# A change to a kernel

A Trainium2 kernel in raw Bass. Each change is traced through the code before it is run; then its result is given, and at the end why.

## The inputs

From the reference program:

~~~python
D_MODEL = 1024
BATCH = 1
SEQ = 1024
DEPTH = 1
N_HEADS = 8
N_KV_HEADS = 2
HEAD_DIM = 64
ATTN_WIDTH = N_HEADS * HEAD_DIM
CONV_CH = D_MODEL - ATTN_WIDTH
N_IDX_HEADS = 8
IDX_DIM = 64
TOPK_MAX = 256
CONV_K = 31
D_FF = 4 * D_MODEL
ROPE_THETA = 500000.0
Q_BLOCK = 128
EPS = 1e-6
SPLITS = (ATTN_WIDTH, N_KV_HEADS * HEAD_DIM, N_KV_HEADS * HEAD_DIM,
          N_IDX_HEADS * IDX_DIM, IDX_DIM, N_IDX_HEADS, 2 * CONV_CH)
D_IN = ATTN_WIDTH + 4 * N_KV_HEADS * HEAD_DIM // 2 + N_IDX_HEADS * IDX_DIM + IDX_DIM + N_IDX_HEADS + 2 * CONV_CH
CHUNK = 64
MIX_WIDTH = D_MODEL
POOL_WIDTH = D_MODEL // 2
POOL_GROUPS = 4
POOL_GROUP_DIM = POOL_WIDTH // POOL_GROUPS
POOL_WINDOWS = (2, 4, 8, 16)
GDN_WIDTH = MIX_WIDTH - POOL_WIDTH
GDN_HEADS = 4
GDN_HEAD_DIM = GDN_WIDTH // GDN_HEADS
CONV_WIDTH = 4
D_FF_2 = 4 * D_MODEL
IN_WIDTH = POOL_WIDTH + 4 * GDN_WIDTH + 2 * GDN_HEADS
_drawn_inputs = setup_inputs
def setup_inputs(seed=0):
    out = dict(first_inputs(seed))
    for name, value in second_inputs(seed + 1).items():
        if name != "x":
            out[name + "_2"] = value
    return out
def setup_inputs(seed=0):
    import zlib
    import numpy as np
    out = dict(_drawn_inputs(seed))
    spreads = {}
    factors = {'b_ada': 3.071,
     'g_mix': 8.0,
     'conv_b': 30.944,
     'conv_norm_g': 23.09,
     'conv_norm_b': 43.07,
     'g_mlp': 5.419,
     'norm_mix_2': 3.5,
     'gdn_norm_2': 22.654,
     'norm_mlp_2': 11.621,
     'norm_final_2': 7.854,
     'pool_scale_2': 3.428}
    for name, (base, spread) in spreads.items():
        noise = np.random.default_rng([zlib.crc32(name.encode()), seed]).standard_normal(out[name].shape)
        drawn = base * np.exp(spread * noise) if base else spread * noise
        out[name] = __import__('jax').numpy.asarray(drawn.astype(out[name].dtype))
    for name, factor in factors.items():
        out[name] = (out[name] * factor).astype(out[name].dtype)
    return out
~~~

## The kernel

This version passes the check below. Parts that the changes do not touch are left out, as marked.

~~~python
import math
from contextlib import ExitStack
import numpy as np
import concourse.bass as bass
from concourse import mybir
ACT = mybir.ActivationFunctionType
ALU = mybir.AluOpType
F32 = mybir.dt.float32
F32R = mybir.dt.float32r
BF16 = mybir.dt.bfloat16
I32 = mybir.dt.int32
I16 = mybir.dt.int16
U16 = mybir.dt.uint16
S = 1024
D = 1024
KT = 8
# ... lines 17 to 47 left out
class Queue:
    def __init__(self, sem):
        self.sem = sem
        self.ops = []
# ... lines 52 to 58 stand in the diff
class Slot:
    def __init__(self, sem):
        self.sem = sem
# ... lines 62 to 66 left out
        self.last = [[] for _ in range(n)]
    def take(self):
        while not self.idle:
            yield lambda: self.idle
        k = min(self.idle, key=lambda k: ended(self.last[k]))
        self.idle.remove(k)
        return k
    def give(self, k, *last):
        self.last[k] = flat(last)
        self.idle.append(k)
def ended(after):
# ... lines 78 to 84 stand in the diff
            live.remove(t)
    def start(t):
# ... lines 87 to 105 stand in the diff
    out = []
    for a in after:
        if a is None:
            continue
        if isinstance(a, list) or (isinstance(a, tuple) and isinstance(a[0], (list, tuple))):
            out += flat(a)
        else:
            out.append(a)
    return out
def program(nc, A, out, dump=None):
    ctx = ExitStack()
    with ctx:
        sem = lambda name: ctx.enter_context(nc.semaphore(name))
        PE, AC, DV, PO, SP = (Queue(sem(n)) for n in ("s_pe", "s_act", "s_dve", "s_pool", "s_sp"))
        base = (nc.sbuf_base + 31) // 32 * 32
        KB = 1024
        def at(name, kb, shape, dt=F32):
            return nc.alloc_sbuf_tensor_at(name, shape, dt, offset=base + int(kb * KB))
        ps = ctx.enter_context(nc.psum_tensor("ps", [128, 4096], F32))
        def size(a):
            return math.prod(a.shape[1:])
        def small_type(a):
# ... lines 128 to 134 stand in the diff
                return q.put(lambda e: e.tensor_scalar(o, i, s1, None, op0), flat(after), us)
            return q.put(lambda e: e.tensor_scalar(o, i, s1, s2, op0, op1), flat(after), us)
        def tt(q, o, a, b, op, *after):
            us = 0.06 + size(o) * (0.165 if op == ALU.pow else 0.00225 if q is PO else 0.00105)
            return q.put(lambda e: e.tensor_tensor(o, a, b, op), flat(after), us)
        def stt(q, o, a, s, b, op0, op1, *after):
            return q.put(lambda e: e.scalar_tensor_tensor(out=o, in0=a, scalar=s, in1=b, op0=op0, op1=op1), flat(after),
                         0.06 + 0.00105 * size(o))
        def ttr(q, o, a, b, init, op0, op1, acc, *after):
            return q.put(lambda e: e.tensor_tensor_reduce(o, a, b, 1.0, init, op0, op1, acc), flat(after), 0.1 + 0.00105 * size(o))
        def cp(q, o, i, *after):
            return q.put(lambda e: e.tensor_copy(o, i), flat(after), 0.06 + 0.00105 * size(o))
        def act(o, i, f, *after, **kw):
            us = 0.2 + 0.00075 * size(o) + (0.2 if "accum_out" in kw else 0.0)
            return AC.put(lambda e: e.activation(o, i, f, **kw), flat(after), us)
        def mm(o, w, x, start, stop, *after):
            us = max(size(x), 64) * (0.00042 if x.dtype == F32R else 0.00168)
            return PE.put(lambda e: e.matmul(o, w, x, start=start, stop=stop), flat(after), us)
        def tr(o, i, idn, *after):
# ... lines 154 to 160 stand in the diff
        bus = [0.0]
        def memset(q, o, v, *after):
            return q.put(lambda e: e.memset(o, v), flat(after), 0.06 + 0.0003 * size(o))
        def bank(b, n=1):
            return ps[:, 512 * b:512 * (b + n)]
        vec = at("vec", 0, [128, NVEC])
        cst = at("cst", 1.25, [128, CST2_AT])
        ones = at("ones", 3, [128, 128])
        small = at("small", 3.5, [128, 256])
        WRAW, WHL, HH, Z = 5, 13, 45, 109
        raw = [at(f"raw{i}", WRAW + 4 * i, [128, 8, 128]) for i in range(2)]
        whl = [at(f"whl{i}", WHL + 8 * i, [128, 2, 8, 128], F32R) for i in range(4)]
        Hhi = at("Hhi", HH, [128, 8, 1024], F32R)
        Hlo = at("Hlo", HH + 32, [128, 8, 1024], F32R)
        def v(name, j=0, n=1):
            a = VEC[name][0] + j
            return vec[:, a:a + n]
        def c(name):
            a, n = CST[name]
            return cst[:, a:a + n]
        small_at = [0]
        def sm(n):
            a = small_at[0]
            small_at[0] += n
            assert small_at[0] <= 256
            return small[:, a:a + n]
        ident = c("ident")
        mod = sm(48)
        d_vec, d_cst, d_c, d_pos = (Slot(sem(n)) for n in ("d_vec", "d_cst", "d_c", "d_pos"))
        d_x = [Slot(sem(f"d_x{i}")) for i in range(8)]
        d_ada = [Slot(sem(f"d_ada{i}")) for i in range(4)]
        d_raw = [Slot(sem(f"d_raw{i}")) for i in range(2)]
        d_out = Slot(sem("d_out"))
        pairs = Buffers(4)
        class Weights:
            def __init__(self):
                self.n = len(STREAM)
                self.loaded = []
                self.split = []
# ... lines 200 to 205 stand in the diff
                if N_P2 <= i < N_O2:
# ... lines 207 to 213 stand in the diff
                for i in range(len(self.split), min(n, self.n)):
# ... lines 215 to 223 left out
            def get(self, i):
                s = whl[self.slot(i)]
                return s[:, 0], s[:, 1], self.split[i]
            def free(self, i, tok):
                self.freed[i] = tok
        W = Weights()
# ... lines 230 to 248 left out
        def gemm(*args):
            return finish(gemm_steps(*args))
# ... lines 251 to 267 left out
        X = at("X", Z, [128, 8, 1024])
        xn = [at(f"xn{i}", Z + 33 + 4 * i, [128, 1024]) for i in range(2)]
        bc0 = at("bc0", Z + 41, [128, 1024])
# ... lines 271 to 287 stand in the diff
        def columns(o, src, first, last, *after, blocks=range(8)):
            tok = None
            for n, b in enumerate(blocks):
                tok = mm(o[:, 128 * n:128 * (n + 1)], src[:, 128 * b:128 * (b + 1)], ones[:, :],
                         first and n % 4 == 0, last and n % 4 == 3, *(after if n == 0 else []))
            return tok
# ... lines 294 to 305 stand in the diff
        ada_in = {}
        t_mod = {}
        def load_ada(j):
            s = ada_n[0] % 4
            ada_n[0] += 1
            ada_in[j] = (ada[s], s, dma(ada[s][:, :], A["ada"][j], d_ada[s], ada_free[s]))
        def modulation(j, silu_c, *after):
            buf, s, t = ada_in[j]
# ... lines 314 to 366 stand in the diff
        a1 = ts(DV, ang[:, :], ang[:, :], LIM, -LIM, ALU.min, ALU.max, a1)
# ... lines 368 to 371 left out
        qi = at("qi", Z, [128, 4, 768])
        KHi, KLi = (at(n, Z + 16 + 4 * i, [128, 1024], F32R) for i, n in enumerate(("KHi", "KLi")))
        acc = [at(f"acc{i}", Z + 24 + 4 * i, [128, 1024]) for i in range(2)]
        q = at("q", Z, [128, 4, 1024])
        KH = [at(f"KH{g}", Z + 16 + 8 * g, [128, 1024], F32R) for g in range(2)]
# ... lines 377 to 384 stand in the diff
        lok = at("lok", Z + 60.75, [128, NKEY], U16)
# ... lines 386 to 392 stand in the diff
# ... lines 393 to 395 left out
        rots, accs = Buffers(3), Buffers(2)
# ... lines 397 to 413 stand in the diff
# ... lines 414 to 421 left out
# ... lines 422 to 430 stand in the diff
        def index_keys(p, t):
# ... lines 432 to 452 left out
        pads = [memset(PO, glu[j][:, 0:32], 0.0, xfree) for j in range(4)]
# ... lines 454 to 458 left out
        def gate(j, p, t):
# ... lines 460 to 464 left out
# ... lines 465 to 518 stand in the diff
            old = [done["scores"], [t_key[i] for i in t_key]]
            r, rd = yield from rope(kf, bank(2 * p, 2), 0, t, old)
# ... lines 521 to 542 left out
        def query(n, p, t):
            yield lambda: len(t_k) == 2 and t_v
            r, rd = yield from rope(q[:, n, :], bank(2 * p, 2), 0, t, t_k, t_v)
# ... lines 546 to 552 stand in the diff
                p = yield from pairs.take()
# ... lines 554 to 560 stand in the diff
# ... lines 561 to 585 left out
        def scores():
# ... lines 587 to 592 left out
            for i in (7, 6, 5, 4, 3, 2):
# ... lines 594 to 607 left out
                for h in range(8):
# ... lines 609 to 615 left out
                    wait.append((h, act(o[:, 0:n], o[:, 0:n], ACT.Relu, m, scale=0.125), p))
# ... lines 617 to 621 left out
                    if h == 3 and i > 2:
# ... lines 623 to 629 stand in the diff
        Tt, cnt, dlt, need, thr, PA, PB, lack = (sm(6) for _ in range(8))
        t_mb = {}
        jnk_free = [None, None]
        jnk_n = [0]
        def select(tiles, signs):
            col = lambda a, i: a[:, colno[i]:colno[i] + 1]
            c0, c1 = colno[tiles[0]], colno[tiles[0]] + len(tiles)
            part = lambda a: a[:, c0:c1]
# ... lines 638 to 640 left out
            if signs:
                p = yield from pairs.take()
# ... lines 643 to 665 stand in the diff
                t_junk[0] = act(bank(2 * p, 2)[:, 0:n], span(src, i), ACT.Sign, tok, keys[i], t_junk[0], bias=col(Tt, i), accum_out=col(cnt, i))
                return t_junk[0]
# ... lines 668 to 679 stand in the diff
                return tok
            def start(first, *after):
                return memset(DV, part(Tt), 0.5 - first if signs else first, *after)
# ... lines 683 to 706 left out
            for i in tiles:
# ... lines 708 to 710 left out
                e, s = (rot[r][:, 512 * k:512 * (k + 1)].bitcast(U16)[:, 0:n] for k in range(2))
                g = rot[r][:, 512:1024].bitcast(BF16)[:, 0:n]
                a = ts(DV, e, span(hik, i), col(PA, i), None, ALU.is_equal, None, tA, keys[i], rots.last[r], hold)
                a = stt(DV, e, span(lok, i), col(PB, i), e, ALU.is_equal, ALU.mult, a, tB)
                b = DV.put(lambda q_: q_.tensor_tensor_scan(s, e, c("zero").to_broadcast([128, n]), 0.0, ALU.add, ALU.max),
                           flat([a, t_cst]), 0.06 + 0.00105 * n)
                b = stt(DV, e, s, col(lack, i), e, ALU.is_le, ALU.mult, b, t_l)
                yield DV, []
                a = ts(DV, g, span(hik, i), col(PA, i), NEG, ALU.is_le, ALU.mult, b)
                a = stt(DV, g, span(lok, i), col(PB, i), g, ALU.is_le, ALU.mult, a)
# ... lines 721 to 725 left out
        def attention():
# ... lines 727 to 861 left out
            pairs.give(Op, o_free)
# ... lines 863 to 875 stand in the diff
                a = tt(DV, lsum[:, :], lsum[:, :], yv[j][:, :], ALU.add, a)
# ... lines 877 to 890 left out
# ... lines 891 to 898 stand in the diff
            pairs.give(p, t)
            for j in range(4):
                yield AC, [t[j]]
# ... lines 902 to 909 stand in the diff
            lo = tt(PO if j % 2 else DV, Hlo[:, 4 + j, :], yv[j][:, :], Hhi[:, 4 + j, :].bitcast(F32), ALU.subtract, t_cv["hi", j], t_att)
            t_mix.append([t_cv["hi", j], lo])
        conv_all = [y_tok[j] for j in range(4)]
        W.held[2] = [pt for pt in (t_att, jnk_free)]
        W.held[3] = [conv_all, t_mix, t_att]
        W.upto(N_O1 + 2)
        XT = at("XT", Z, [128, 8, 1024])
# ... lines 917 to 924 left out
        def modulations():
            loaded = 0
            for n, j in enumerate(mods):
                while loaded < min(32, n + (3 if n < 21 else 2)):
                    s = place(loaded)
                    ada_in[mods[loaded]] = ada[s], s, dma(ada[s][:, :], A["ada"][mods[loaded]], d_ada[s], ada_free[s])
                    loaded += 1
                yield DV, [ada_in[j][2], t_cs2]
                modulation(j, cs2, t_cs2)
        sqs = [at(f"sqs{i}", Z + 48.5 + 4 * i, [128, 1024]) for i in range(2)]
        ssum = at("ssum", Z + 56.5, [128, 1024])
        def square_sums(acc_, sq, *after):
            last = {0: [], 1: []}
            def add(i, hf, tok):
# ... lines 939 to 941 left out
                if n:
# ... lines 943 to 956 stand in the diff
            for hf in range(2):
                sl = slice(512 * hf, 512 * hf + 512)
                for i in range(8):
# ... lines 960 to 963 left out
                    for k in range(8):
                        yield PE, [t_in[k], free[p]]
                        for m, (w, x) in enumerate(((hi, Hhi), (hi, Hlo), (lo, Hhi))):
                            t = mm(bank(2 * p), w[:, k], x[:, k, sl], k == 0 and m == 0, k == 7 and m == 2, t_in[k], split, free[p])
# ... lines 968 to 974 stand in the diff
            a = stt(DV, XT[:, i, sl], bank(2 * p), mod[:, 16 + i:17 + i], XT[:, i, sl], ALU.mult, ALU.add, t, t_xt[i], t_mod[16 + i])
# ... lines 976 to 982 stand in the diff
        xm_free = [t_att] * 4
        def norm1(hf):
# ... lines 985 to 991 stand in the diff
# ... lines 992 to 1010 left out
        def mlp(n0, t_in, start, t_res, scale, drain, cap, by_half):
# ... lines 1012 to 1057 left out
            def down(g):
# ... lines 1059 to 1062 left out
                for sl in HALVES if g == 15 and by_half else (slice(0, 1024),):
                    for d in range(8):
# ... lines 1065 to 1077 left out
                        a = drain(d, sl, o, t, t_res[d], g == 15)
# ... lines 1079 to 1089 left out
            for hf in range(2):
# ... lines 1091 to 1097 stand in the diff
                        yield lambda: scale is None or len(scale) == 2
                        p = yield from pairs.take()
# ... lines 1100 to 1106 stand in the diff
        def main1():
            yield from output(N_O1, t_in1, lambda i: 16 + i in t_mod, drain1, t_half)
            yield lambda: len(t_x1) == 16
            t_res.extend([t_x1[d, 0], t_x1[d, 1]] for d in range(8))
            yield from mlp(N_M1, t_h2, lambda: [t_h2[hf][k] for hf in range(2) for k in range(8)] + list(t_x1.values()) + [t_sq1[0], t_sq1[1]],
                           t_res, None, drain_mlp1, N_P2 + 2, False)
# ... lines 1113 to 1123 left out
        d_sp = [Slot(sem(f"d_sp{i}")) for i in range(8)]
        t_in2, t_spill, sq_tok, t_gg = [], [], [], []
        def next_rows(d, a):
# ... lines 1127 to 1137 left out
                               ts(DV, s2[:, :], sqa[0][:, :], gf2[:, 0:1], 0.0, ALU.mult, ALU.add, q_, t_gg)])
# ... lines 1139 to 1145 stand in the diff
            return both, [both[h // 2][:, h % 2] for h in range(4)]
# ... lines 1147 to 1153 stand in the diff
        gpad = at("gpad", 4.5, [128, 128])
        W2 = WHL + 16
# ... lines 1156 to 1158 left out
        scr = [at(f"scr{i}", Z + kb if kb > 50 else W2 + kb, [128, 4, 128])
               for i, kb in enumerate((9.9375, 11.9375, 13.9375, 84, 90, 92))]
# ... lines 1161 to 1165 left out
        d_cst2, d_wpool = Slot(sem("d_cst2")), Slot(sem("d_wpool"))
# ... lines 1167 to 1173 left out
        tok = {}
# ... lines 1175 to 1287 left out
        SILUZ = [at(f"siluz{j}", Z + 4 * j, [128, 1024]) for j in range(4)]
# ... lines 1289 to 1319 left out
        r1, r2, r3 = sm(8), sm(8), sm(8)
        def norms2():
# ... lines 1322 to 1329 left out
            bank_done(s_2, a)
# ... lines 1331 to 1337 stand in the diff
        def stream():
# ... lines 1339 to 1384 left out
        def delta(p):
            heads = (2 * p, 2 * p + 1)
            pend = []
            def rest_of(it, h, g, gc, t_d, t_qk):
                DT = scr[0] if it % 2 == 0 else scr[2]
# ... lines 1390 to 1402 left out
            for h in heads:
                for g in range(2):
                    DT = scr[0] if it % 2 == 0 else scr[2]
# ... lines 1406 to 1599 left out
        for h in range(4):
# ... lines 1601 to 1609 stand in the diff
# ... lines 1610 to 1614 left out
        W.held[2] = W.held[3] = [pair_end[1], tok["scr"], tok["gemm"], [tok["pout", g] for g in range(4)], tok["xread"]]
        sqt = [at(f"sqt{i}", Z + 85 + 4 * i, [128, 1024]) for i in range(2)]
        ssum2 = at("ssum2", Z + 93, [128, 1024])
        t_x3all = [t_x3[i] for i in range(8)]
        add2, t_sq2 = square_sums(ssum2, sqt, tok["scr"], t_rbc, t_x3all)
# ... lines 1620 to 1626 stand in the diff
# ... lines 1627 to 1629 left out
        def split4(hf):
            sl = HALVES[hf]
            for i in range(8):
                yield lambda: hf in t_half2 and (i, hf) in t_x4
                yield AC, [t_x4[i, hf], t_half2[hf]]
                hi = act(Hhi[:, i, sl], XT[:, i, sl], ACT.Copy, t_x4[i, hf], t_half2[hf], scale=v("norm_mlp_2", i))
                yield DV, [hi]
                lo = stt(DV, Hlo[:, i, sl], XT[:, i, sl], v("norm_mlp_2", i), Hhi[:, i, sl].bitcast(F32), ALU.mult, ALU.subtract, hi)
                t_h4[hf][i] = [hi, lo]
        def norm4():
            t = t_bc4
# ... lines 1641 to 1647 stand in the diff
            scale2.extend([bc4[:, :], t])
# ... lines 1649 to 1655 left out
        ssum3 = at("ssum3", Z + 93, [128, 1024])
        add3, t_sq3 = square_sums(ssum3, sqt, t_bc4)
        def main2():
            yield from output(N_O2, [t_mix2[k] for k in range(8)], lambda i: True, drain2, t_half2)
            yield lambda: len(t_x4) == 16
            t_res2.extend([t_x4[d, 0], t_x4[d, 1]] for d in range(8))
            yield from mlp(N_M2, t_h4, lambda: [t_h4[hf][k] for hf in range(2) for k in range(8)] + [t_sq2[0], t_sq2[1], t_bc4],
                           t_res2, scale2, drain_mlp2, N_M2 + 64, True)
        def last_norm(hf):
# ... lines 1665 to 1678 stand in the diff
                tail.append((dst, ap))
# ... lines 1680 to 1684 left out
        for q in queues:
            for _, after in q.ops:
                for who, n in after:
                    if isinstance(who, Queue):
                        needed.setdefault(who.sem.name, set()).add(n)
        rank = {k: {n: r + 1 for r, n in enumerate(sorted(s))} for k, s in needed.items()}
        def emit(q, e):
            seen = {}
            mine = rank.get(q.sem.name, {})
            for n, (fn, after) in enumerate(q.ops):
                for who, m in after:
                    val = rank[who.sem.name][m] if isinstance(who, Queue) else m
                    if seen.get(who.sem.name, 0) < val:
# ... lines 1698 to 1721 left out
    def put(name, a):
        at, n = CST[name]
        k[:, at:at + n] = a
# ... lines 1725 to 1742 left out
def layout(inp):
# ... lines 1744 to 1762 left out
    w1 = g["w_in"][0]
    qc, kc, vc, qic = w1[:, 0:512], w1[:, 512:640], w1[:, 640:768], w1[:, 768:1280]
# ... lines 1765 to 1771 stand in the diff
# ... lines 1772 to 1794 left out
def kernel(**inputs):
# ... lines 1796 to 1799 left out
    A = {n: nc.dram_tensor(n, a.shape, mybir.dt.from_np(a.dtype), kind="ExternalInput").ap() for n, a in arrays.items()}
    A["spill"] = nc.dram_tensor("spill", (8, 128, 1024), F32).ap()
# ... lines 1802 to 1806 left out
~~~

## The check

Each version is built for the chip and then run in the instruction-level simulator with its race detector on. The run must end, and the outputs must be finite and agree with the reference within bounds. A version can fail by a data race, a semaphore race, a deadlock, NaN or inf, wrong values, a read of memory that it has not written, or a refusal by the build. The simulator fills memory that was never written with NaN and refuses most reads of bytes that still belong to an earlier tile.

## Change 1, to the kernel above

~~~diff
--- before.py
+++ after.py
@@ -52,7 +52,7 @@
         self.at = 0.0
         self.ends = []
     def put(self, fn, after, us=0.1):
-        self.at = max(self.at, ended(after) + 0.06) + us
+        self.at = max(self.at, ended(after) + 0.13) + us
         self.ops.append((fn, after))
         self.ends.append(self.at)
         return (self, len(self.ops) - 1)
@@ -78,7 +78,8 @@
     return max([who.ends[n] for who, n in flat(after)], default=0.0)
 def together(threads, fresh):
     live = []
-    def step(t):
+    def step(n):
+        t = live[n]
         try:
             t[2] = next(t[0])
         except StopIteration:
@@ -87,19 +88,20 @@
         if callable(t[2]):
             return -1.0 if t[2]() else math.inf
         q, after = t[2]
-        return max(q.at, ended(after)) + t[1]
+        return max(q.at, ended(after))
     threads = list(threads)
     while threads or live:
-        for g, bias in threads:
-            live.append([g, bias, None])
-            step(live[-1])
+        for g, rank in threads:
+            live.append([g, rank, None])
+            step(len(live) - 1)
         threads = fresh[:]
         fresh.clear()
         if threads or not live:
             continue
-        t = min(live, key=start)
-        assert start(t) < math.inf
-        step(t)
+        starts = [start(t) for t in live]
+        first = min(starts)
+        assert first < math.inf
+        step(min((t[1], s, n) for n, (t, s) in enumerate(zip(live, starts)) if s <= first + 0.2)[2])
         threads += fresh
         fresh.clear()
 def flat(after):
@@ -128,7 +130,7 @@
             return a.dtype in (BF16, I16, U16)
         def ts(q, o, i, s1, s2, op0, op1, *after, acc=None):
             n = size(o)
-            us = 0.06 + n * (0.0011 if q is PO else 0.00055)
+            us = 0.06 + n * (0.0011 if q is PO or i.name == "ps" else 0.00055)
             if acc is not None:
                 return q.put(lambda e: e.tensor_scalar(o, i, s1, s2, op0, op1, accum_out=acc), flat(after), us + 0.13)
             if op1 is None:
@@ -154,7 +156,7 @@
             return PE.put(lambda e: e.transpose(o, i, idn), flat(after), 0.11)
         def dma(o, i, slot, *after):
             slot.n += 16
-            t = SP.put(lambda e: e.dma_start(o, i).then_inc(slot.sem, 16), flat(after), 0.05)
+            t = SP.put(lambda e: e.dma_start(o, i).then_inc(slot.sem, 16), flat(after), 0.45)
             bus[0] = max(bus[0], SP.ends[t[1]]) + 128 * size(o) * 4 / 3.5e5
             slot.ends[slot.n] = bus[0] + 2.0
             return (slot, slot.n)
@@ -200,6 +202,7 @@
                 self.freed = {}
                 self.held = [None] * 4
                 self.user = [None] * 4
+                self.limit = 4
             def slot(self, i):
                 if i < N_O1:
                     return i if i < 4 else (i - 4) % 2
@@ -207,7 +210,7 @@
                     return (i - N_P2) % 2
                 return (i - N_O1) % 4 if i < N_P2 else (i - N_O2) % 4
             def load(self, n):
-                for i in range(len(self.loaded), min(n, self.n)):
+                for i in range(len(self.loaded), min(n, self.limit)):
                     self.loaded.append(dma(raw[i % 2][:, :, :], A["w"][STREAM[i]], d_raw[i % 2],
                                            self.split[i - 2] if i >= 2 else None))
             def upto(self, n):
@@ -271,17 +274,16 @@
         cs = at("cs", Z + 45, [128, 1024])
         ada = [at(f"ada{i}", Z + 49 + 4 * i, [128, 1024]) for i in range(4)]
         sq = [at(f"sq{i}", Z + 65 + 4 * i, [128, 1024]) for i in range(2)]
-        dg = at("dg", Z + 33, [128, 8, 128])
+        xsq = at("xsq", Z + 89, [128, 1024])
         cosT = at("cosT", Z + 81, [128, 1024])
         sinT = at("sinT", Z + 85, [128, 1024])
         rt = [at(f"rt{i}", Z + 89 + 4 * i, [128, 1024]) for i in range(2)]
         posi = at("posi", Z + 77, [128, 1024], I32)
         ang = at("ang", Z + 73, [128, 1024])
         t_x = [dma(X[:, i, :], A["x"][i], d_x[i]) for i in range(8)]
+        t_c = dma(cs[:, :], A["c"].to_broadcast([128, 1024]), d_c)
         t_vec = dma(vec[:, :], A["vec"], d_vec)
         t_cst = dma(cst[:, :], A["cst"][:, 0:CST2_AT], d_cst)
-        a = dma(cs[:, :], A["c"].to_broadcast([128, 1024]), d_c)
-        t_cs = act(cs[:, :], cs[:, :], ACT.Silu, a)
         t_ones = memset(DV, ones[:, :], 1.0)
         mhalf = sm(8)
         t_mhalf = memset(PO, mhalf, -0.5)
@@ -294,12 +296,11 @@
         def rstd_columns(o, ss, n, *after):
             a = ts(DV, o, ss, 1.0 / n, EPS, ALU.mult, ALU.add, *after)
             return tt(PO, o, o, mhalf[:, 0:o.shape[1]], ALU.pow, a, t_mhalf)
-        def broadcast(o, diag, col, *after):
+        def broadcast(o, col, *after):
             n = col.shape[1]
-            a = tt(DV, diag[:, 0:n, :], ident.unsqueeze(1).to_broadcast([128, n, 128]),
-                   col.unsqueeze(2).to_broadcast([128, n, 128]), ALU.mult, *after)
-            for b in range(0, n, 4):
-                t = mm(o[:, 128 * b:128 * b + 512], ones[:, :], diag[:, b:b + 4, :], True, True, a)
+            for b in range(n):
+                t = mm(o[:, 128 * b:128 * b + 128], col[:, b:b + 1].to_broadcast([128, 128]), ident, b % 4 == 0, b % 4 == 3 or b == n - 1,
+                       *([t_cst, *after] if b == 0 else []))
             return t
         ada_n = [0]
         ada_free = [None] * 4
@@ -314,53 +315,64 @@
             b = ttr(DV, buf[:, :], buf[:, :], silu_c[:, :], v("b_ada", j), ALU.mult, ALU.add, mod[:, j:j + 1], t, t_vec, *after)
             ada_free[s] = b
             t_mod[j] = b
-        t_col = []
-        for i in range(8):
-            a = act(sq[i % 2][:, :], X[:, i, :], ACT.Square, t_x[i], t_col[i - 2] if i >= 2 else None)
-            t_col.append(columns(bank(0, 2), sq[i % 2], i == 0, i == 7, a, t_ones))
         load_ada(8)
         load_ada(0)
         W.load(2)
         load_ada(9)
         load_ada(1)
         t_pos = dma(posi[:, :], A["pos"].to_broadcast([128, 1024]), d_pos)
+        t_s = [None]
+        for i in range(8):
+            a = act(sq[i % 2][:, :] if i else xsq[:, :], X[:, i, :], ACT.Square, t_x[i], t_s[i - 1] if i >= 3 else None)
+            t_s.append(tt(DV, xsq[:, :], xsq[:, :], sq[i % 2][:, :], ALU.add, a, t_s[-1]) if i else a)
+        t_cs = act(cs[:, :], cs[:, :], ACT.Silu, t_c)
+        a = columns(bank(0, 2), xsq, True, True, t_s[-1], t_ones)
+        modulation(8, cs, t_cs)
+        r8 = sm(8)
+        a = rstd_columns(r8, bank(0, 2)[:, 0:1024:128], D, a)
+        modulation(0, cs, t_cs)
+        a = broadcast(bank(2, 2), r8, a)
+        t_dg = a
+        load_ada(10)
+        load_ada(2)
         W.upto(2)
-        modulation(8, cs, t_cs)
-        modulation(0, cs, t_cs)
-        r8 = sm(8)
-        a = rstd_columns(r8, bank(0, 2)[:, 0:1024:128], D, t_col[-1])
-        a = broadcast(bank(2, 2), dg, r8, a, t_cst)
-        t_bc0 = act(bc0[:, :], bank(2, 2), ACT.Copy, a)
         free = pairs.last
         free[0] = [a]
-        free[1] = [t_bc0]
         Amul = sm(8)
         t_h = []
-        xn_free = [None, None]
+        xn_free = [t_dg, None]
         for i in range(8):
             if i:
                 modulation(8 + i, cs, t_cs)
                 modulation(i, cs, t_cs)
-            if 1 <= i < 7:
-                load_ada(9 + i)
-                load_ada(1 + i)
+            if 1 <= i < 6:
+                load_ada(10 + i)
+                load_ada(2 + i)
             g = stt(DV, Amul[:, i:i + 1], mod[:, 8 + i:9 + i], 1.0, v("g_mix", i), ALU.add, ALU.mult, t_mod[8 + i])
             s = xn[i % 2]
-            a = stt(DV, s[:, :], X[:, i, :], Amul[:, i:i + 1], bc0[:, :], ALU.mult, ALU.mult, t_x[i], t_bc0, g, xn_free[i % 2])
+            a = stt(DV, s[:, :], X[:, i, :], Amul[:, i:i + 1], bc0[:, :] if i else bank(2, 2), ALU.mult, ALU.mult,
+                    t_x[i], t_bc0 if i else t_dg, g, xn_free[i % 2])
             hi = act(Hhi[:, i, :], s[:, :], ACT.Identity, a, t_mod[i], bias=mod[:, i:i + 1])
-            lo = stt(DV, Hlo[:, i, :], s[:, :], mod[:, i:i + 1], Hhi[:, i, :].bitcast(F32), ALU.add, ALU.subtract, hi)
+            if i == 0:
+                t_bc0 = act(bc0[:, :], bank(2, 2), ACT.Copy, t_dg)
+                free[1] = [t_bc0, a]
+            if i < 2:
+                lo = stt(DV, Hlo[:, i, :], s[:, :], mod[:, i:i + 1], Hhi[:, i, :].bitcast(F32), ALU.add, ALU.subtract, hi)
+            else:
+                a = ts(PO, s[:, :], s[:, :], 1.0, mod[:, i:i + 1], ALU.mult, ALU.add, hi)
+                lo = tt(PO, Hlo[:, i, :], s[:, :], Hhi[:, i, :].bitcast(F32), ALU.subtract, a)
             xn_free[i % 2] = lo
             t_h.append([hi, lo])
             if i == 0:
                 W.upto(4)
+        W.limit = W.n
         C1 = 6.25
         C2 = math.floor((2 * math.pi - C1) * 2 ** 16) / 2 ** 16
         C3 = 2 * math.pi - C1 - C2
         MAGIC = 12582912.0
         LIM = 3.1415925
-        a0 = cp(DV, ang[:, :], posi[:, :], t_pos)
-        a0 = ts(DV, ang[:, :], ang[:, :], c("freq"), None, ALU.mult, None, a0, t_cst)
-        a1 = ts(DV, rt[0][:, :], ang[:, :], 1.0 / (2 * math.pi), MAGIC, ALU.mult, ALU.add, a0)
+        a0 = act(ang[:, :], posi[:, :], ACT.Copy, t_pos, t_cst, scale=c("freq"))
+        a1 = ts(DV, rt[0][:, :], ang[:, :], 1.0 / (2 * math.pi), MAGIC, ALU.mult, ALU.add, a0, t_dg)
         a1 = ts(DV, rt[0][:, :], rt[0][:, :], MAGIC, None, ALU.subtract, None, a1)
         for k in (C1, C2, C3):
             a1 = stt(DV, ang[:, :], rt[0][:, :], -k, ang[:, :], ALU.mult, ALU.add, a1)
@@ -377,8 +389,7 @@
         KL = [at(f"KL{g}", Z + 20 + 8 * g, [128, 1024], F32R) for g in range(2)]
         glu = [at(f"glu{j}", Z + 32 + j * 4.125, [128, 1056]) for j in range(4)]
         W2 = WHL + 16
-        yv = [at("y0", Z + 48.5, [128, 1024])] + [at(f"y{j}", Z + 32 + (j - 1) * 4.125, [128, 1024]) for j in range(1, 4)]
-        yd = at("yd", W2 + 8, [128, 1024])
+        yv = [at("y0", Z + 48.5, [128, 1024])] + [at(f"y{j}", Z + 32 + (j - 1) * 4.125, [128, 1024]) for j in (1, 2)] + [at("y3", W2 + 8, [128, 1024])]
         NKEY = 128 * 33
         hik = at("hik", Z + 52.5, [128, NKEY], I16)
         mb = at("mb", Z + 52.5, [128, NKEY], BF16)
@@ -386,7 +397,7 @@
         V = at("V", Z + 69, [128, 8, 128])
         QS = [at(f"QS{i}", Z + 73 + 4 * i, [128, 8, 128], F32R) for i in range(2)]
         rot = [at("rot0", Z + 89, [128, 1024]), at("rot1", Z + 93, [128, 1024]), at("rot2", W2 + 12, [128, 1024])]
-        jnk = [at("jnk0", Z + 97, [128, 896], U16), at("jnk1", W2, [128, 896], U16)]
+        jnk = [at("jnk0", Z + 97, [128, 896], U16), at("jnk1", W2, [128, 1024], U16)]
         PT = [at(f"PT{i}", W2 + 2 + 2 * i, [128, 4, 128]) for i in range(3)]
         early_P = [at(f"eP{i}", HH + 48 + i, [128, 256]) for i in range(3)]
         early_S = [at(f"eS{i}", HH + 52 + i, [128, 256]) for i in range(2)]
@@ -397,17 +408,26 @@
         rots.last[0] = rots.last[1] = [t_cos, t_sin]
         fresh = []
         w4 = [W.get(n) for n in range(4)]
-        t_qi = [None] * 4
-        for kt in range(KT):
-            for n in range(4):
-                t_qi[n] = gemm(bank(2 * n, 2), w4[n], (Hhi, Hlo), [(kt, kt)], kt == 0, kt == KT - 1,
-                               t_h[kt], free[n] if kt == 0 else None)
+        t_first = [None] * 4
+        def first_product(n, kt, m):
+            part, x = ((0, Hhi), (1, Hhi), (0, Hlo))[m]
+            for half in range(2):
+                t_first[n] = mm(bank(2 * n + half), w4[n][part][:, kt], x[:, kt, 512 * half:512 * half + 512], kt == 0 and m == 0,
+                             kt == KT - 1 and m == 2, w4[n][2][part], t_h[kt][m // 2], free[n] if kt == 0 else None)
+        for kt in range(KT - 2):
+            for m in range(3):
+                for n in range(4):
+                    first_product(n, kt, m)
         for n in range(4):
-            W.free(n, t_qi[n])
+            for kt in (KT - 2, KT - 1):
+                for m in range(3):
+                    first_product(n, kt, m)
+        for n in range(4):
+            W.free(n, t_first[n])
         pairs.idle.clear()
         xfree = t_h
         hold = []
-        hold.append(t_qi)
+        hold.append(t_first)
         def rope(o, src, t0, src_tok, *after, rows=128):
             n = 1024 - t0
             k = yield from rots.take()
@@ -422,9 +442,9 @@
             rots.give(k, r)
             return r, b
         t_qr, t_ki, t_ws, glu_tok, t_k, t_v, t_q, done = {}, [], [], {}, [], [], [], {}
-        def query_turn(n):
-            t_qr[n], rd = yield from rope(qi[:, n, :], bank(2 * n, 2)[:, 256:1024], 256, t_qi[n], xfree)
-            pairs.give(n, rd)
+        def query_turn(n, p, t):
+            t_qr[n], rd = yield from rope(qi[:, n, :], bank(2 * p, 2)[:, 256:1024], 256, t, xfree)
+            pairs.give(p, rd)
         wif, kr = acc
         small_1 = small_at[0]
         ws = sm(48).rearrange("p (i h) -> p i h", h=8)
@@ -465,54 +485,32 @@
             glu_tok[j] = tt(DV, glu[j][:, 32:], glu[j][:, 32:], rot[k][:, :], ALU.mult, a_tok[j], b)
             rots.give(k, glu_tok[j])
         y_tok = {}
-        left = {}
         def conv_pool():
-            tok = None
-            for j in range(4):
-                yield lambda: j in glu_tok and (j == 0 or j - 1 in y_tok)
-                left[j] = [0, 31]
+            for j in range(3):
+                yield lambda: j in glu_tok
                 y, after = yv[j], [glu_tok[j], pads, y_tok.get(j - 1)]
                 yield PO, after
                 a = ts(PO, y[:, :], glu[j][:, 2:1026], v("conv_w", 31 * j), v("conv_b", j), ALU.mult, ALU.add, *after, xfree)
-                left[j][0] = 1
-                while left[j][0] < left[j][1]:
-                    k = left[j][0]
-                    left[j][0] += 1
+                for k in range(1, 31):
                     r = yield from rots.take()
                     src, w = glu[j][:, 2 + k:1026 + k], v("conv_w", 31 * j + k)
-                    if AC.at + 0.5 < PO.at:
-                        m = act(rot[r][:, :], src, ACT.Copy, after, rots.last[r], hold, scale=w)
-                    else:
-                        yield PO, rots.last[r]
-                        m = ts(PO, rot[r][:, :], src, w, 0.0, ALU.mult, ALU.add, after, rots.last[r], hold)
+                    yield AC, [after, rots.last[r]]
+                    m = act(rot[r][:, :], src, ACT.Copy, after, rots.last[r], hold, scale=w)
                     yield PO, [m]
                     a = tt(PO, y[:, :], y[:, :], rot[r][:, :], ALU.add, a, m)
                     rots.give(r, a)
-                done[j, "pool"] = a
-                yield lambda: (j, "dve") in done
-                if done[j, "dve"]:
-                    yield DV, [a]
-                    a = tt(DV, y[:, :], y[:, :], yd[:, :], ALU.add, a, done[j, "dve"])
                 y_tok[j] = a
         def conv_dve():
-            last = [hold]
-            for j in range(4):
-                yield lambda: j in left and left[j][0] > 0
-                a = None
-                while left[j][0] < left[j][1]:
-                    yield DV, [glu_tok[j]]
-                    if left[j][0] >= left[j][1]:
-                        break
-                    left[j][1] -= 1
-                    k = left[j][1]
-                    src, w = glu[j][:, 2 + k:1026 + k], v("conv_w", 31 * j + k)
-                    if a is None:
-                        a = ts(DV, yd[:, :], src, w, None, ALU.mult, None, glu_tok[j], pads, last, y_tok.get(j - 1))
-                    else:
-                        a = stt(DV, yd[:, :], src, w, yd[:, :], ALU.mult, ALU.add, a)
-                done[j, "dve"] = a
-                yield lambda: j in y_tok
-                last = [y_tok[j]]
+            yield lambda: 3 in glu_tok
+            a, y = None, yv[3]
+            for k in range(31):
+                yield DV, [glu_tok[3]]
+                src, w = glu[3][:, 2 + k:1026 + k], v("conv_w", 93 + k)
+                if k == 0:
+                    a = ts(DV, y[:, :], src, w, v("conv_b", 3), ALU.mult, ALU.add, glu_tok[3], pads, hold)
+                else:
+                    a = stt(DV, y[:, :], src, w, y[:, :], ALU.mult, ALU.add, a)
+            y_tok[3] = a
         def key(p, t):
             yield lambda: "scores" in done and len(t_key) == 6
             kf = q[:, 3, :]
@@ -546,7 +544,7 @@
             pairs.give(p, rd)
             t_q.append(r)
         def projections():
-            todo = ([index_keys], [gate_input, 0], [gate, 0], [gate_input, 1], [gate, 1], [key], [value],
+            todo = ([query_turn, 3], [gate_input, 0], [gate, 0], [gate_input, 1], [gate, 1], [key], [value],
                     *([query, n] for n in range(4)), [gate_input, 2], [gate, 2], [gate_input, 3], [gate, 3])
             for n, (then, *arg) in enumerate(todo):
                 n += 4
@@ -554,7 +552,7 @@
                 W.upto(min(n + 2, N_O1))
                 t = yield from paced(gemm_steps(bank(2 * p, 2), W.get(n), (Hhi, Hlo), [(k, k) for k in range(8)], True, True, free[p]))
                 W.free(n, t)
-                fresh.append((then(*arg, p, t), 0.0))
+                fresh.append((then(*arg, p, t), 1))
             done["proj"] = t
         koff = {}
         for i in (3, 4, 5, 6, 2, 7):
@@ -623,7 +621,7 @@
                         t_qs[i - 1] = split_low((i - 1) % 2, qi, sl, t_qs[i - 1])
                 qs_free[k] = [m]
                 yield from add(*wait.pop(0))
-                fresh.append((sortable(i, s, sums_of[0]), 0.0))
+                fresh.append((sortable(i, s, sums_of[0]), 1))
             done["scores"] = [qs_free[0], qs_free[1]]
         SIGNS, COUNTS = (2, 7), (3, 4, 5, 6)
         colno = {3: 0, 4: 1, 5: 2, 6: 3, 2: 4, 7: 5}
@@ -643,23 +641,16 @@
                 t_junk = [free[p]]
             def count(i, src, tok):
                 n = 128 * (i + 1)
-                k = jnk_n[0] % 2
-                jnk_n[0] += 1
+                k = jnk_n[0] % 2 if i < 7 else 1
+                jnk_n[0] = k + 1
                 jnk_free[k] = ts(DV, jnk[k][:, 0:n], span(src, i), col(Tt, i), col(need, i), ALU.is_ge, ALU.add,
                                  tok, keys[i], jnk_free[k], hold, xfree, acc=col(cnt, i))
                 return jnk_free[k]
             def count_all(src, tok):
                 n = []
                 for i in tiles:
-                    if i < 7:
-                        yield DV, []
-                        n.append(count(i, src, tok))
-                    else:
-                        r = yield from rots.take()
-                        yield DV, rots.last[r]
-                        n.append(ts(DV, rot[r][:, 0:512].bitcast(U16), span(src, i), col(Tt, i), col(need, i), ALU.is_ge, ALU.add,
-                                    tok, keys[i], rots.last[r], hold, acc=col(cnt, i)))
-                        rots.give(r, n[-1])
+                    yield DV, []
+                    n.append(count(i, src, tok))
                 return n
             def sign(i, src, tok):
                 n = 128 * (i + 1)
@@ -668,12 +659,15 @@
             def search(src, tok):
                 step = 32768.0
                 for _ in range(16):
-                    yield (AC if signs else DV), [tok]
-                    n = [(sign if signs else count)(i, src, tok) for i in tiles]
+                    n = []
+                    for i in tiles:
+                        yield (AC if signs else DV), [tok]
+                        n.append((sign if signs else count)(i, src, tok))
                     if signs:
                         yield DV, n
                         b = [ts(DV, col(dlt, i), col(cnt, i), col(thr, i), 0.5, ALU.is_ge, ALU.subtract, t, tok) for i, t in zip(tiles, n)]
                     else:
+                        yield DV, n
                         b = ts(DV, part(dlt), part(cnt), 0.0, 0.5, ALU.is_ge, ALU.subtract, n, tok)
                     tok = stt(DV, part(Tt), part(dlt), -step if signs else step, part(Tt), ALU.mult, ALU.add, b)
                     step /= 2
@@ -863,13 +857,12 @@
             pairs.give(Tp, pt_bank)
         lsq = [at(f"lsq{j}", HH + 16 + 4 * j, [128, 1024]) for j in range(2)]
         lsum = at("lsum", HH + 24, [128, 1024])
-        ldg = at("ldg", HH + 28, [128, 8, 128])
         r8b = sm(8)
         t_cv = {}
         def conv_norm():
             yield lambda: "proj" in done and len(y_tok) == 4
             t_h_read = done["proj"]
-            yield DV, [y_tok[3]]
+            yield DV, [y_tok[2], y_tok[3]]
             a = tt(DV, lsum[:, :], yv[0][:, :], yv[1][:, :], ALU.add, [y_tok[j] for j in range(4)], t_h_read)
             for j in (2, 3):
                 yield DV, []
@@ -891,8 +884,8 @@
             yield PE, [s]
             a = columns(o, lsum, True, True, s, t[3])
             a = rstd_columns(r8b, o[:, 0:1024:128], 512, a)
-            yield DV, [a]
-            a = broadcast(o, ldg, r8b, a, t_h_read)
+            yield PE, [a]
+            a = broadcast(o, r8b, a)
             for j in range(4):
                 yield DV, [a]
                 t[j] = tt(DV, yv[j][:, :], yv[j][:, :], o, ALU.mult, a)
@@ -902,8 +895,8 @@
                 t[j] = act(yv[j][:, :], yv[j][:, :], ACT.Silu, t[j], scale=v("conv_norm_g", j), bias=v("conv_norm_b", j))
                 hi = act(Hhi[:, 4 + j, :], yv[j][:, :], ACT.Copy, t[j], t_cv[3], a)
                 t_cv["hi", j] = hi
-        together([(query_turn(n), -0.3) for n in range(4)] + [(projections(), 0.2), (scores(), -0.3), (select(SIGNS, True), -0.5),
-                 (select(COUNTS, False), -0.4), (attention(), 0.0), (conv_pool(), 0.0), (conv_dve(), 1.5), (conv_norm(), 0.0)], fresh)
+        together([(index_keys(0, t_first[0]), 1)] + [(query_turn(n, n + 1, t_first[n + 1]), 1) for n in range(3)] + [(projections(), 2), (scores(), 1), (select(SIGNS, True), 0),
+                 (select(COUNTS, False), 3), (attention(), 2), (conv_pool(), 4), (conv_dve(), 5), (conv_norm(), 2)], fresh)
         t_att = done["att"]
         t_proj = done["proj"]
         for j in range(4):
@@ -943,14 +936,14 @@
                     a = tt(DV if DV.at < PO.at + 0.6 else PO, acc_[:, sl], acc_[:, sl], sq[n % 2][:, sl], ALU.add, a, last[hf][n - 1])
                 last[hf].append(a)
             return add, last
-        def row_norm(r, diag, p, acc_, hf, after):
+        def row_norm(r, p, acc_, hf, after):
             o = bank(2 * p)
             yield PE, [after]
             a = columns(o, acc_, True, True, after, free[p], blocks=range(4 * hf, 4 * hf + 4))
             yield DV, [a]
             a = rstd_columns(r, o[:, 0:512:128], D, a)
-            yield DV, [a]
-            return broadcast(bank(2 * p + 1), diag, r, a, t_att)
+            yield PE, [a]
+            return broadcast(bank(2 * p + 1), r, a)
         add1, t_sq1 = square_sums(ssum, sqs, t_att, conv_all, t_mix)
         t_x1, t_half, t_h2 = {}, {}, [{}, {}]
         def output(n0, t_in, ready, drain, halves):
@@ -968,7 +961,7 @@
                     W.free(n, t)
                     W.upto(n + 3)
                     yield lambda: ready(i)
-                    fresh.append((drain(i, hf, sl, p, t), -0.2))
+                    fresh.append((drain(i, hf, sl, p, t), 0))
                 halves[hf] = t
         def drain1(i, hf, sl, p, t):
             yield DV, [t]
@@ -976,7 +969,6 @@
             pairs.give(p, a)
             t_x1[i, hf] = a
             add1(i, hf, a)
-        dg2 = [at(f"dg2{i}", Z + 69 + 2 * i, [128, 4, 128]) for i in range(2)]
         r8c = sm(8)
         xm = [at(f"xm{i}", Z + 73 + 2 * i, [128, 512]) for i in range(4)]
         Amul2 = sm(8)
@@ -985,7 +977,7 @@
             yield lambda: len(t_sq1[hf]) == 8 and hf in t_half
             sl = slice(512 * hf, 512 * hf + 512)
             p = yield from pairs.take()
-            bc = yield from row_norm(r8c[:, 4 * hf:4 * hf + 4], dg2[hf], p, ssum, hf, t_sq1[hf][-1])
+            bc = yield from row_norm(r8c[:, 4 * hf:4 * hf + 4], p, ssum, hf, t_sq1[hf][-1])
             for i in range(8):
                 yield lambda: 32 + i in t_mod and 24 + i in t_mod
                 yield DV, [bc]
@@ -1091,7 +1083,7 @@
                 for f in range(3):
                     t = yield from up(f, first[f], hf)
                     if hf == 1:
-                        fresh.append((hidden(f, first[f], t), -0.3))
+                        fresh.append((hidden(f, first[f], t), 0))
             for g in range(17):
                 for f in (2 * g, 2 * g + 1):
                     if 3 <= f < 32:
@@ -1100,7 +1092,7 @@
                         W.upto(min(chunk["up", f // 2] + f % 2 + 2, cap))
                         for hf in range(2):
                             t = yield from up(f, p, hf)
-                        fresh.append((hidden(f, p, t), -0.3))
+                        fresh.append((hidden(f, p, t), 0))
                         yield PE, []
                 if g > 0:
                     yield from down(g - 1)
@@ -1139,7 +1131,7 @@
             else:
                 sq_tok.append([tt(PO, s1[:, :], s1[:, :], sqa[d % 2][:, :], ALU.add, q_, sq_tok[-1]),
                                stt(DV, s2[:, :], sqa[d % 2][:, :], gf2[:, d:d + 1], s2[:, :], ALU.mult, ALU.add, q_, sq_tok[-1])])
-        together([(main1(), 0.0), (norm1(0), -0.2), (norm1(1), -0.2), (modulations(), 0.3)], fresh)
+        together([(main1(), 1), (norm1(0), 0), (norm1(1), 0), (modulations(), 2)], fresh)
         t_x2, t_mlp = t_res, done["mlp"]
         def heads4(name, kb):
             both = [at(f"{name}{p}", Z + 40 * p + kb, [128, 2, 8, 128]) for p in range(2)]
@@ -1147,7 +1139,6 @@
         (_, KN), (_, KTp), (_, QT), (_, VN), (QD2, QD) = (
             heads4(n, 8 * i) for i, n in enumerate(("KN", "KTp", "QT", "VN", "QD")))
         rrbc = at("rrbc", Z + 80, [128, 1024])
-        dg3 = at("dg3", Z + 84, [128, 8, 128])
         Nd, Rb, Qb, rowb = (at(n, Z + 84 + 2 * i, [128, 16, 32]) for i, n in enumerate(("Nd", "Rb", "Qb", "rowb")))
         vtmp = at("vtmp", Z + 94, [128, 1024])
         un = [at(f"un{i}", Z + 98 + 0.125 * i, [128, 32]) for i in range(6)]
@@ -1331,7 +1322,7 @@
             a = ts(DV, r2, r2, 1.0 / D, EPS, ALU.mult, ALU.add, a)
             a = tt(PO, r2, r2, mhalf, ALU.pow, a)
             a = tt(DV, r3, r1, r2, ALU.mult, a)
-            a = broadcast(o, dg3, r3, a, sq_tok)
+            a = broadcast(o, r3, a)
             a = act(rrbc[:, :], o, ACT.Copy, a, t_old)
             bank_done(s, a)
             tok["rr"] = a
@@ -1601,9 +1592,8 @@
             gate_out(h)
         d_xt = [Slot(sem(f"d_xt{i}")) for i in range(8)]
         rbc = at("rbc", Z + 84, [128, 1024])
-        dg4 = at("dg4", Z + 88, [128, 8, 128])
         o, old, s = job_banks()
-        a = broadcast(o, dg4, r1, tok["r1"], old, tok["scr"])
+        a = broadcast(o, r1, tok["r1"], old)
         t_rbc = act(rbc[:, :], o, ACT.Copy, a, tok["scr"])
         bank_done(s, t_rbc)
         t_x3 = {}
@@ -1620,7 +1610,6 @@
         t_x4, t_half2, t_h4, scale2, t_x5 = {}, {}, [{}, {}], [], {}
         r4, r5 = sm(8), sm(8)
         bc4 = at("bc4", Z + 81, [128, 1024])
-        dg5 = [at(f"dg5{i}", Z + 85 + 2 * i, [128, 4, 128]) for i in range(2)]
         def drain2(i, hf, sl, p, t):
             yield DV, [t, t_x3[i]]
             a = tt(DV, XT[:, i, sl], bank(2 * p), XT[:, i, sl], ALU.add, t, t_x3[i])
@@ -1641,7 +1630,7 @@
             for hf in range(2):
                 yield lambda: len(t_sq2[hf]) == 8
                 p = yield from pairs.take()
-                a = yield from row_norm(r4[:, 4 * hf:4 * hf + 4], dg5[hf], p, ssum2, hf, [t_sq2[hf][-1], t_sq2[hf][-2], t_x3all])
+                a = yield from row_norm(r4[:, 4 * hf:4 * hf + 4], p, ssum2, hf, [t_sq2[hf][-1], t_sq2[hf][-2], t_x3all])
                 yield AC, [a]
                 t.append(act(bc4[:, HALVES[hf]], bank(2 * p + 1), ACT.Copy, a, t_x3all, tok["rr"], [tok["z", j] for j in range(4)]))
                 pairs.give(p, t[-1])
@@ -1665,14 +1654,14 @@
             yield lambda: len(t_sq3[hf]) == 8
             sl = HALVES[hf]
             p = yield from pairs.take()
-            a = yield from row_norm(r5[:, 4 * hf:4 * hf + 4], dg5[hf], p, ssum3, hf, [t_sq3[hf][-1], t_sq3[hf][-2]])
+            a = yield from row_norm(r5[:, 4 * hf:4 * hf + 4], p, ssum3, hf, [t_sq3[hf][-1], t_sq3[hf][-2]])
             for i in range(8):
                 yield DV, [a]
                 b = stt(DV, XT[:, i, sl], XT[:, i, sl], v("norm_final_2", i), bank(2 * p + 1), ALU.mult, ALU.mult, a, t_sq3[hf], t_x5[i, hf])
                 if out is not None:
                     dma(out[i][:, sl], XT[:, i, sl], d_out, b)
             pairs.give(p, b)
-        together([(main2(), 0.0), (split4(0), -0.2), (split4(1), -0.2), (norm4(), 0.0), (last_norm(0), 0.0), (last_norm(1), 0.0)], fresh)
+        together([(main2(), 1), (split4(0), 0), (split4(1), 0), (norm4(), 0), (last_norm(0), 1), (last_norm(1), 1)], fresh)
         tail = []
         if dump:
             for name, (ap, dst) in dump(locals()).items():
@@ -1765,7 +1754,7 @@
     kiw = np.concatenate([w1[:, 1280:1352], np.zeros((1024, 56), f)], 1)
     cu = w1[:, 1352:2376]
     cu = np.concatenate([cu[:, 128 * j + o:128 * j + o + 128] for j in range(4) for o in (0, 512)], 1)
-    w1 = np.concatenate([qic, kiw, cu[:, 0:512], kc, vc, qc, cu[:, 512:1024]], 1)
+    w1 = np.concatenate([kiw, qic, cu[:, 0:512], kc, vc, qc, cu[:, 512:1024]], 1)
     def mlp(wu, wd):
         u, d = up(wu), wd.reshape(32, 128, 8, 128)
         out = []
~~~

### Trace

1. Hunks in order.
- `put`, `together`, `ts` and `dma` costs: scheduling estimates and ranks; they alter issue order only.
- `W.limit = 4`: caps weight loads until `W.limit = W.n`.
- `dg` removed; `xsq` at Z+89 shares bytes with `rt[0]`; `t_c` split from the Silu.
- `broadcast`: n matmuls, stationary `col[:, b:b+1].to_broadcast([128,128])`, moving `ident`.
- First norm: square sum on DV into `xsq`, `bank(0,2)`, `bank(2,2)`, `bc0`, `ada` slots, Pool path for `Hlo`, `ang` on ACT.
- `yv[3]` moves to W2+8, `yd` removed, `jnk1` widened to 1024.
- `first_product` replaces `gemm`; `query_turn(n,p,t)`; weight order `kiw, qic`.
- `conv_pool` takes j=0..2, `conv_dve` takes j=3.
- `count` for i=7 uses `jnk[1]`; `search` yields per tile.
- `ldg`, `dg2`..`dg5` removed; `broadcast` and `row_norm` callers updated.

2. `emit` raises a wait only for tokens in `after`, skipped when `seen` already holds that value for that semaphore. Lines 1698 to 1721 are left out. Off PE, same-engine pairs therefore need a token or an earlier wait that covers them, directly or through another engine.

3. Square sum. i=0 writes `xsq` on ACT. i=1 writes `sq[1]`, and the add waits on `a` and `t_s[-1]`=t_s[1]. `t_s[0]` is None and `t_s[m+1]` belongs to trip m. At i=3, `sq[1]` was last read by trip 1's add, `t_s[2]` = `t_s[i-1]`. At i=7, `t_s[6]` is trip 5's add, the last reader of `sq[1]`. i=2 is the first use of `sq[0]`. Both buffers are reused only after their reader.

4. `rt[0]` over `xsq`: the first write carries `t_dg`. That is the last broadcast matmul, issued after the `columns` matmuls that read `xsq`. The Trainium skill, in "PSUM — Partial Sum Buffer", states that matmuls complete in program order and that two engines on one bank and quadrant collide, reads against reads included. The PE reads are finished before DV writes.

5. New `broadcast`: out[m,n] = Σ_k col[k,b]·ident[k,n] = col[n,b], the same value as the old diagonal form. `start` at b=0 and 4 clears each bank's bits, and b=1..3 write fresh columns and overwrite. The stationary operand is fp32 in SBUF, with dim 0 stepping one row and free step 0. On a zero step for a stationary operand the Trainium skill does not say; this stays an open build risk. The dropped waits (`t_att`, `sq_tok`, `tok["scr"]`, `t_h_read`) guarded the diagonal buffers, which are gone. In `row_norm`, bank 2p+1 follows `columns`, which waited on `free[p]`.

6. `bank(2,2)` readers. DV reads it at i=0 (token `a`). ACT runs `hi`, which waits on `a`, and then `t_bc0` reads the banks with only `t_dg`. The wait on `a` stands ahead of it on the ACT queue, so the DV read has completed and no collision arises. `free[1] = [t_bc0, a]` guards `first_product(1,0,0)`. `free[0]` is now the broadcast's last matmul, which follows the Pool pow and through it the DV read of `bank(0,2)`.

7. `ada` slots. Loads 8,0,9,1 take slots 0..3. Loads 10,2 take slots 0,1 after modulations 8,0. At i=1, modulations 9,1 free slots 2,3 for 11,3. At i=5, loads 15,7 take slots 2,3, freed by modulations 13,5. All sixteen are loaded, each behind `ada_free[s]`.

8. Pool path, i≥2. The `ts` on PO rewrites `s` after `hi`; the `tt` waits on it and reads `Hhi`, whose token PO has already seen. Operands are SBUF only. `xn_free` holds the Pool token. Pool writing `Hlo` also stands in the printed line `tt(PO if j % 2 else DV, Hlo[:, 4 + j, :]...`, so the destination type is in use there. `act(ang, posi, Copy, scale=c("freq"))` uses the pointer-scale Copy form of `split4`; the int32 input is new, and positions below 2^24 convert exactly. `cs` is read by Silu after `t_c`.

9. Weights. `W.upto(4)` at i=0 splits chunks 2 and 3, after `W.upto(2)` split 0 and 1; loads beyond 3 wait for `W.limit = W.n`. The bodies of `upto` and `gemm_steps` are left out. `first_product` forms hi·Hhi, lo·Hhi, hi·Hlo, with `t_h[kt][0]` for m=0,1 and `t_h[kt][1]` for m=2. `start` falls once per bank at kt=0, m=0, and banks 0..7 are distinct. Pair 0 holds `kiw` for `index_keys(0, ...)`, pairs 1..3 hold qic 0..2, chunk 4 is qic 3 through `[query_turn, 3]`. This matches the new concatenation.

10. `yv[3]` at W2+8 (whl[3] bytes): the first write waits on `hold`, which contains `t_first`, the last readers of whl[3]. It ends at W2+12 where `rot2` starts. `W.held[3]` includes `conv_all`. `jnk1` is 2048 bytes from W2 and ends at `PT0`, W2+2. `jnk_n[0] = k + 1` still alternates. `count_all` with i=7 chains through `jnk_free[1]`.

11. `yv[1]` and `yv[2]` lie over `glu[0]` and `glu[1]`. Their first write waits on `y_tok[j-1]`, the last Pool add, which waited on the last ACT read `m`; each earlier `m` was waited on by an earlier add in the chain. Closed by that token.

12. Removed waits in the convolution. `pads` are Pool memsets of `glu[j][:,0:32]` after `xfree`. `conv_dve` k=0 waits on `pads`. The old `ts(PO, y, ...)` also waited on `xfree`; `y3` is outside the Z region, so that wait is not needed. In `conv_pool`, `rot[r]` is written by ACT after `rots.last[r]` and `hold`.

13. `ang` at Z+73 is a fresh range, apart from `sq[1]` (Z+69..73). `V` at Z+69 and `hik` at Z+52.5 overlay `sq` and `ada`. Their writers' waits are left out. The last `ada` and `sq` readers precede every `t_h[7]` token through `g` and `a`, and `t_first` follows those.

14. `ident` was previously guarded by `t_cst` at one call; now every broadcast carries it. The Pool `ts` reads `mod[:, i]` after `hi`, which waited on `t_mod[i]`. The stt `g` reads `vec`; `t_mod` waited on `t_vec`.

15. Scheduler. Threads blocked on a lambda have start infinity and fall outside `first + 0.2`. Tokens always name earlier-issued ops, so semaphore waits cannot form a cycle. Can the tracing stall? `query_turn(3)` holds a pair and needs a rot; `conv_pool` returns each rot after one add. `key` holds a pair until `scores` is done, as before, and query 3 is projected first, ahead of `key`. `select(SIGNS)` and `scores` also take pairs; the hold pattern is partly left out. The new order could expose an omitted wait in unprinted threads, for example the shared `jnk` buffers; those are chained by `jnk_free`.

16. Weighing. No printed line shows an unordered access, an unwritten read or a wrong index. Possible faults, ranked: refusal of the zero-step stationary operand at build, then a race exposed in unprinted threads by the reordering. The riskiest new access is the ACT read of `bank(2,2)` after the DV read, closed by `hi = act(Hhi[:, i, :], s[:, :], ACT.Identity, a, ...)` standing ahead of it. The forecast is a pass.

Verdict before the run: it passes the check (chance of passing: 60 in 100).

### Result

The version failed with a data race.

~~~text
RaceCondition: Single-core race (core 0)
READ(rot0_103) without proper synchronization with prior op WRITE(rot0_103) which is Activation instruction #218, but this READ is only synchronized with Activation instructions through #215.
Prior Instruction I-13364 : ACT Activation wait:S[s_pool]>=68 out=[dt.float32@rot0_103_set:[[1024, 128], [1, 1024]]] in=[dt.float32@glu0_89_set+24:[[1056, 128], [1, 1024]], 0, dt.float32@vec_49_set+135:[[293, 128], [1, 1]], 0] func=ActivationFunctionType.Copy  update:S[s_act]++1
Current Instruction I-16047 : DVE TensorScalarPtr wait:S[s_dve]>=431 out=[dt.uint16@rot0_103_set+1024:[[2048, 128], [1, 1024]]] in=[dt.uint16@rot0_103_set:[[2048, 128], [1, 1024]], 0, dt.float32@cst_50_set+386:[[387, 128], [0, 1024]]] op0=AluOpType.add reverse0=False op1=AluOpType.max reverse1=False apply_transpose=False is_tensor_scalar_addr=False is_scalar_tensor_tensor=True is_tensor_tensor_scan=True negate_second_output=False  update:S[s_dve]++1
~~~

## Trying a fix

The message sets a DVE scan reading 1,024 uint16 of `rot0` against Activation #218, the `glu0` convolution product that wrote `rot0`; the scan is ordered only through #215. In `select`, `lambda q_: q_.tensor_tensor_scan(s, e, ...)` closes over `s`, `e` and `n`, and `emit` calls it after tracing, when they hold the last tile's values. With `SIGNS` (2, 7), tile 2's scan likely runs with tile 7's buffer and n = 128·8 = 1024, while its own waits cover the buffer it took. The slip stood before the change, harmless when the tiles drew one buffer; the new ranks and issue order in `together` likely gave them different ones. The repair must fix each tile's operands at tracing. More waits would still leave the wrong operand. The printed helpers close over parameters only.

~~~diff
--- before.py
+++ after.py
@@ -707,5 +707,5 @@
                 a = ts(DV, e, span(hik, i), col(PA, i), None, ALU.is_equal, None, tA, keys[i], rots.last[r], hold)
                 a = stt(DV, e, span(lok, i), col(PB, i), e, ALU.is_equal, ALU.mult, a, tB)
-                b = DV.put(lambda q_: q_.tensor_tensor_scan(s, e, c("zero").to_broadcast([128, n]), 0.0, ALU.add, ALU.max),
+                b = DV.put(lambda q_, s=s, e=e, n=n: q_.tensor_tensor_scan(s, e, c("zero").to_broadcast([128, n]), 0.0, ALU.add, ALU.max),
                            flat([a, t_cst]), 0.06 + 0.00105 * n)
                 b = stt(DV, e, s, col(lack, i), e, ALU.is_le, ALU.mult, b, t_l)
~~~

Default arguments bind each tile's slices and length when the scan is queued, so it reads the `e` that the preceding `stt` wrote, behind its token, in the buffer whose last user was awaited. `fn` still takes one engine argument. No space or count changes. The risk is a second fault later in the run, in left-out waits exposed by the new order or in the later norms. The zero-step broadcast has already built. A pass is likelier than not. Chance of passing: 77 in 100.

The patched version passed the check.

The run confirms the binding: with `s=s, e=e, n=n` alone the version passes, so the patch cures the fault. It was not run on a chip. It adds no wait and gives up no part of the change. That each trip draws its slot and sets `n` in left-out lines, and that the tiles shared one buffer before, are guesses; the cause states the shared buffer, in "harmless when the tiles drew one buffer", without having run it. No other printed place needs mending.

## Why change 1 failed

The deciding rule comes from the code: `put` stores the lambda for `emit`, which takes operands from the last trip, while the waits `flat([a, t_cst])` are fixed per trip. The diff removes no wait from the scan or from the two instructions that write `e` before it; likely the old schedule gave the tiles of one `select` the same slot (not run). A chip would be harmed too: the scan can overwrite half of the slot during a convolution tap, and it leaves the tile's own `s` uncomputed.

The trace in hindsight. No step visited the printed loop in `select` that holds the scan. Step 1 said the scheduling changes "alter issue order only". They also alter slot choice, because `take` picks `min(self.idle, key=lambda k: ended(self.last[k]))` by estimated time. Step 12 checked only the writer's side, "`rot[r]` is written by ACT after `rots.last[r]` and `hold`". Listing the other users of `rot` leads to the inline lambda: its neighbours go through `ts` and `stt`, which bind operands as arguments.

Step 15 placed the risk "in unprinted threads", and step 16's "No printed line shows an unordered access" is false. The slot and index counts of steps 3, 7 and 10 recount correctly. The top-ranked fault, refusal of the zero-step stationary operand, did not occur. The patched version keeps that `broadcast`, which settles nothing about the chip.

To carry over. When a change alters the cost model or thread ranks that drive build-time slot choice, visit every user of the shared slots, unchanged lines included. Check that any instruction queued as an inline lambda inside a loop, and called after later trips have run, binds the operands that change from trip to trip, as its waits do.
